# Later start for the prompt's expert-row gathers in the second sequence, with a shifted row budget

A Trainium2 kernel in raw Bass, reviewed for correctness before it was run.

## The reference

~~~python
import math
import jax, jax.numpy as jnp
from jax import lax
import numpy as np
D_MODEL = 1024
BATCH = 1
SEQ = 512
DEPTH = 1
DEC_BATCH = 1
DEC_SEQ = 512
PAST_LEN = 128
N_HEADS = 8
N_KV_HEADS = 2
Q_GROUP = N_HEADS // N_KV_HEADS
HEAD_DIM = 64
WINDOW = 128
ATTN_BLOCK = 128
ATTN_WIDTH = N_HEADS * HEAD_DIM
KV_WIDTH = N_KV_HEADS * HEAD_DIM
N_FOURIER_GROUPS = 8
FOURIER_GROUP_DIM = 64
FOURIER_WIDTH = N_FOURIER_GROUPS * FOURIER_GROUP_DIM
N_BRANCHES = 2
IN_WIDTH = FOURIER_WIDTH + ATTN_WIDTH + 2 * KV_WIDTH + N_BRANCHES * D_MODEL
PEER_HEADS = 8
PEER_NKEYS = 128
PEER_N_EXPERTS = PEER_NKEYS * PEER_NKEYS
PEER_TOPK = 16
PEER_KEY_DIM = 128
PEER_CHUNK = 128
PLE_DIM = 256
DEEPNORM_ALPHA = (2 * DEPTH) ** 0.25
DEEPNORM_BETA = (8 * DEPTH) ** -0.25
LN_EPS = 1e-5
NEG_INF = -1e30
kernel_name = 'hybrid_fnet_swa_peer_encoder'
def layer_norm(x, g, b):
    xf = x.astype(jnp.float32)
    mu = jnp.mean(xf, axis=-1, keepdims=True)
    var = jnp.mean(jnp.square(xf - mu), axis=-1, keepdims=True)
    y = (xf - mu) * lax.rsqrt(var + LN_EPS) * g.astype(jnp.float32) + b.astype(jnp.float32)
    return y.astype(x.dtype)
def alibi_slopes():
    h = jnp.arange(1, N_HEADS + 1, dtype=jnp.float32)
    return jnp.exp2(-8.0 * h / N_HEADS)
def fourier_mix(f):
    B, S, _ = f.shape
    fg = f.reshape(B, S, N_FOURIER_GROUPS, FOURIER_GROUP_DIM).astype(jnp.float32)
    out = jnp.fft.fftn(fg, axes=(1, 3), norm='ortho').real
    return out.reshape(B, S, FOURIER_WIDTH).astype(f.dtype)
def window_attention(q, k, v, sink):
    B, S, _ = q.shape
    nb = S // ATTN_BLOCK
    f32 = jnp.float32
    qb = q.reshape(B, nb, ATTN_BLOCK, N_KV_HEADS, Q_GROUP, HEAD_DIM).astype(f32)
    def neighbours(t):
        tp = jnp.pad(t.reshape(B, S, N_KV_HEADS, HEAD_DIM).astype(f32),
                     ((0, 0), (ATTN_BLOCK, ATTN_BLOCK), (0, 0), (0, 0)))
        tp = tp.reshape(B, nb + 2, ATTN_BLOCK, N_KV_HEADS, HEAD_DIM)
        return jnp.concatenate([tp[:, :-2], tp[:, 1:-1], tp[:, 2:]], axis=2)
    kb = neighbours(k)
    vb = neighbours(v)
    s = jnp.einsum('bnqkgd,bnskd->bnkgqs', qb, kb) * (HEAD_DIM ** -0.5)
    qi = jnp.arange(ATTN_BLOCK)
    kj = jnp.arange(3 * ATTN_BLOCK)
    rel = qi[:, None] + ATTN_BLOCK - kj[None, :]
    kpos = (jnp.arange(nb)[:, None] - 1) * ATTN_BLOCK + kj[None, :]
    valid = (jnp.abs(rel) <= WINDOW)[None] & ((kpos >= 0) & (kpos < S))[:, None, :]
    slopes = alibi_slopes().reshape(N_KV_HEADS, Q_GROUP)
    bias = -slopes[:, :, None, None] * jnp.abs(rel).astype(f32)[None, None]
    bias = jnp.where(valid[:, None, None], bias[None], NEG_INF)
    s = s + bias[None]
    sk = sink.astype(f32).reshape(N_KV_HEADS, Q_GROUP)[None, None, :, :, None]
    m = jnp.maximum(jnp.max(s, axis=-1), sk)
    pr = jnp.exp(s - m[..., None])
    denom = jnp.sum(pr, axis=-1) + jnp.exp(sk - m)
    o = jnp.einsum('bnkgqs,bnskd->bnkgqd', pr, vb) / denom[..., None]
    return o.transpose(0, 1, 4, 2, 3, 5).reshape(B, S, ATTN_WIDTH).astype(q.dtype)
def peer(x, w_q, keys, u, v):
    B, S, D = x.shape
    f32 = jnp.float32
    xt = x.reshape(-1, PEER_CHUNK, D)
    def chunk(xc):
        C = xc.shape[0]
        qh = (xc @ w_q).reshape(C, PEER_HEADS, 2, PEER_KEY_DIM).astype(f32)
        sc = jnp.einsum('chpd,hpnd->chpn', qh, keys.astype(f32))
        s1, i1 = lax.top_k(sc[:, :, 0], PEER_TOPK)
        s2, i2 = lax.top_k(sc[:, :, 1], PEER_TOPK)
        cand = (s1[..., :, None] + s2[..., None, :]).reshape(C, PEER_HEADS, PEER_TOPK * PEER_TOPK)
        cidx = (i1[..., :, None] * PEER_NKEYS + i2[..., None, :]).reshape(C, PEER_HEADS, PEER_TOPK * PEER_TOPK)
        fs, fi = lax.top_k(cand, PEER_TOPK)
        eidx = jnp.take_along_axis(cidx, fi, axis=-1)
        gate = jax.nn.softmax(fs, axis=-1)
        ue = u[eidx].astype(f32)
        act = jax.nn.gelu(jnp.einsum('cd,chkd->chk', xc.astype(f32), ue), approximate=False)
        ve = v[eidx].astype(f32)
        return jnp.einsum('chk,chkd->cd', gate * act, ve).astype(x.dtype)
    return lax.map(chunk, xt).reshape(B, S, D)
def encoder_layer(x, p, w_in, sink, w_fo, w_ao, w_out, ln1_g, ln1_b,
                  pq, pkeys, pu, pv, ple_wg, ple_wp, ln2_g, ln2_b):
    h = x @ w_in
    o0 = FOURIER_WIDTH
    o1 = o0 + ATTN_WIDTH
    o2 = o1 + KV_WIDTH
    o3 = o2 + KV_WIDTH
    f_in, q, k, v, g = h[..., :o0], h[..., o0:o1], h[..., o1:o2], h[..., o2:o3], h[..., o3:]
    f_branch = fourier_mix(f_in) @ w_fo
    a_branch = window_attention(q, k, v, sink) @ w_ao
    gates = jax.nn.sigmoid(g.astype(jnp.float32)).astype(x.dtype)
    merged = gates[..., :D_MODEL] * f_branch + gates[..., D_MODEL:] * a_branch
    x = layer_norm(DEEPNORM_ALPHA * x + merged @ w_out, ln1_g, ln1_b)
    cm = peer(x, pq, pkeys, pu, pv)
    ple = jax.nn.sigmoid((x @ ple_wg).astype(jnp.float32)).astype(x.dtype) * (p @ ple_wp)
    return layer_norm(DEEPNORM_ALPHA * x + cm + ple, ln2_g, ln2_b)
def trunk(x, p_all, emb_ln_g, emb_ln_b, w_in, attn_sink, w_fourier_out, w_attn_out, w_out,
          ln1_g, ln1_b, peer_w_q, peer_keys, peer_u, peer_v, ple_w_gate, ple_w_proj, ln2_g, ln2_b):
    x = layer_norm(x, emb_ln_g, emb_ln_b)
    for i in range(DEPTH):
        x = encoder_layer(x, p_all[i], w_in[i], attn_sink[i], w_fourier_out[i], w_attn_out[i],
                          w_out[i], ln1_g[i], ln1_b[i], peer_w_q[i], peer_keys[i], peer_u[i],
                          peer_v[i], ple_w_gate[i], ple_w_proj[i], ln2_g[i], ln2_b[i])
    return x
def setup_inputs(seed: int = 0) -> dict:
    key = jax.random.key(seed)
    ks = jax.random.split(key, 24)
    f32 = jnp.float32
    def nrm(k, shape, scale):
        return jax.random.normal(k, shape, f32) * scale
    return {
        'x_prompt': nrm(ks[0], (BATCH, SEQ, D_MODEL), 1.0),
        'x_sample': nrm(ks[1], (DEC_BATCH, DEC_SEQ, D_MODEL), 1.0),
        'p_prompt': nrm(ks[2], (DEPTH, BATCH, SEQ, PLE_DIM), 1.0),
        'p_sample': nrm(ks[3], (DEPTH, DEC_BATCH, DEC_SEQ, PLE_DIM), 1.0),
        'emb_ln_g': 1.0 + nrm(ks[4], (D_MODEL,), 0.02),
        'emb_ln_b': nrm(ks[5], (D_MODEL,), 0.02),
        'w_in': nrm(ks[6], (DEPTH, D_MODEL, IN_WIDTH), D_MODEL ** -0.5),
        'attn_sink': nrm(ks[7], (DEPTH, N_HEADS), 1.0),
        'w_fourier_out': nrm(ks[8], (DEPTH, FOURIER_WIDTH, D_MODEL), FOURIER_WIDTH ** -0.5),
        'w_attn_out': nrm(ks[9], (DEPTH, ATTN_WIDTH, D_MODEL), ATTN_WIDTH ** -0.5),
        'w_out': nrm(ks[10], (DEPTH, D_MODEL, D_MODEL), DEEPNORM_BETA * D_MODEL ** -0.5),
        'ln1_g': 1.0 + nrm(ks[11], (DEPTH, D_MODEL), 0.02),
        'ln1_b': nrm(ks[12], (DEPTH, D_MODEL), 0.02),
        'peer_w_q': nrm(ks[13], (DEPTH, D_MODEL, PEER_HEADS * 2 * PEER_KEY_DIM), D_MODEL ** -0.5),
        'peer_keys': nrm(ks[14], (DEPTH, PEER_HEADS, 2, PEER_NKEYS, PEER_KEY_DIM), PEER_KEY_DIM ** -0.5),
        'peer_u': nrm(ks[15], (DEPTH, PEER_N_EXPERTS, D_MODEL), D_MODEL ** -0.5),
        'peer_v': nrm(ks[16], (DEPTH, PEER_N_EXPERTS, D_MODEL), DEEPNORM_BETA),
        'ple_w_gate': nrm(ks[17], (DEPTH, D_MODEL, D_MODEL), D_MODEL ** -0.5),
        'ple_w_proj': nrm(ks[18], (DEPTH, PLE_DIM, D_MODEL), DEEPNORM_BETA * PLE_DIM ** -0.5),
        'ln2_g': 1.0 + nrm(ks[19], (DEPTH, D_MODEL), 0.02),
        'ln2_b': nrm(ks[20], (DEPTH, D_MODEL), 0.02),
    }
def reference(x_prompt, x_sample, p_prompt, p_sample, emb_ln_g, emb_ln_b, w_in, attn_sink,
              w_fourier_out, w_attn_out, w_out, ln1_g, ln1_b, peer_w_q, peer_keys, peer_u,
              peer_v, ple_w_gate, ple_w_proj, ln2_g, ln2_b):
    y_prompt = trunk(x_prompt, p_prompt, emb_ln_g, emb_ln_b, w_in, attn_sink, w_fourier_out,
                     w_attn_out, w_out, ln1_g, ln1_b, peer_w_q, peer_keys, peer_u, peer_v,
                     ple_w_gate, ple_w_proj, ln2_g, ln2_b)
    y_sample = trunk(x_sample, p_sample, emb_ln_g, emb_ln_b, w_in, attn_sink, w_fourier_out,
                     w_attn_out, w_out, ln1_g, ln1_b, peer_w_q, peer_keys, peer_u, peer_v,
                     ple_w_gate, ple_w_proj, ln2_g, ln2_b)
    return (y_prompt, y_sample)
_drawn_inputs = setup_inputs
def setup_inputs(seed=0):
    import zlib
    import numpy as np
    out = dict(_drawn_inputs(seed))
    spreads = {}
    factors = {'attn_sink': 6.114, 'ln2_g': 2.835, 'ln2_b': 2.949}
    for name, (base, spread) in spreads.items():
        noise = np.random.default_rng([zlib.crc32(name.encode()), seed]).standard_normal(out[name].shape)
        drawn = base * np.exp(spread * noise) if base else spread * noise
        out[name] = __import__('jax').numpy.asarray(drawn.astype(out[name].dtype))
    for name, factor in factors.items():
        out[name] = (out[name] * factor).astype(out[name].dtype)
    return out
~~~

## The kernel before

This version passed the check below.

Parts that the change does not touch are left out, as marked.

~~~python
from contextlib import ExitStack
import concourse.bass as bass
from concourse import mybir
F32 = mybir.dt.float32
F32R = mybir.dt.float32r
U32 = mybir.dt.uint32
ALU = mybir.AluOpType
ACT = mybir.ActivationFunctionType
AX_X = mybir.AxisListType.X
P = 128
SEQS = 2
T = 512
NT = T // P
D = 1024
KD = D // P
HEADS, KV_HEADS, HEAD_DIM = 8, 2, 64
Q_GROUP = HEADS // KV_HEADS
WINDOW = 128
FOURIER = 512
FT = FOURIER // P
GROUP_DIM = 64
PEER_HEADS, NKEYS, TOPK = 8, 128, 16
SIDES = 2 * PEER_HEADS
HK = PEER_HEADS * TOPK
PLE = 256
ALPHA = 2 ** 0.25
LN_EPS = 1e-5
NEG_INF = -1e30
LOWEST = -3.0e38
FQK_TILES = FT + FT + KV_HEADS
V_TILE = FQK_TILES
MERGE_AT = V_TILE + 1
OUT_AT = MERGE_AT + 3 * KD
QUERY_AT = OUT_AT + KD
PLE_AT = QUERY_AT + SIDES
LAYER_TILES = PLE_AT + 2 * (KD // 2 + 1)
EXPERT_TILES = NKEYS
STREAM = LAYER_TILES + EXPERT_TILES
OUTS = NT * 2
UNITS = NT * KV_HEADS
BATCH = 8
BATCHES = P // BATCH
EXPS_AT = [9, 20, 31, 42]
NORM_AT = 52
CHOICE_AT = [14, 27, 40, 53]
GATES_AT = 55
SPLIT_P_AT = 9
GATE_BATCHES = NT * BATCHES
PIECE = 32
PIECES = T // PIECE
PIECE_BATCHES = PIECE // BATCH
G_GROUP = 8
NORMS = [(0, 0), (0, 1), (1, 0), (1, 1), (0, 2), (1, 2)]
LN2_LOAD = 4
DEEP = 4
AHEAD = 6
GATHERS = NT * HK
ROWS_DEEP = 4
START_ROWS, UNIT_ROWS = 10, 2
GAP_ROWS, GAPS = 1, 10
BATCH_ROWS, LAST_ROWS = 2, 18
FIRST_VALUES = 18
PAIRS = 3
NORM_PROMPT_AT = 4
def rows_before(j):
    tiles = min(j, OUT_AT) - MERGE_AT + max(0, j - QUERY_AT)
    return START_ROWS + UNITS * UNIT_ROWS + 2 * tiles
def reloaded(n):
    return True
ROWS_LAYER = rows_before(LAYER_TILES - 1)
ROWS_CHOICE = ROWS_LAYER + NT * GAPS * GAP_ROWS
ROWS_GATES = ROWS_CHOICE + GATE_BATCHES * BATCH_ROWS + LAST_ROWS
FIRST_LOADS_AT = GATES_AT + GATE_BATCHES + 2
def rows_at(n):
    return ROWS_GATES + n * (GATHERS - ROWS_GATES) // EXPERT_TILES
def rows_at_choice(tt):
    return ROWS_LAYER + GAPS * GAP_ROWS * (tt + 1)
RELOADED = [n for n in range(EXPERT_TILES) if reloaded(n)]
MADE = [n for n in range(EXPERT_TILES) if not reloaded(n)]
def kept_before(n):
    return len([m for m in RELOADED if m < n and m % DEEP == n % DEEP])
def made_upto(n):
    return len([m for m in MADE if m <= n])
def rows_at_tile(n):
    gates = n - GATES_AT
    return ROWS_LAYER + GAPS * GAP_ROWS * NT * n // GATES_AT if gates < 0 else rows_at_batch(min(gates, GATE_BATCHES))
def rows_at_batch(batch):
    return ROWS_CHOICE + BATCH_ROWS * max(0, batch - 1)
assert SEQS == 2 and FIRST_LOADS_AT + DEEP < EXPERT_TILES and EXPERT_TILES % DEEP == 0
def nth_norm(s, which):
    return NORMS.index((s, which))
def key_tiles(blk):
    return [b for b in (blk - 1, blk, blk + 1) if 0 <= b < NT]
def encoder(nc, x, p_t, weights, u_t, v_rows, keys_t, sink, emb_g, emb_b, ln1_g, ln1_b, ln2_g, ln2_b,
            identity, key_iota, group_dft, token_dft, attn_bias, out):
    ln_params = [(emb_g, emb_b), (ln1_g, ln1_b), (ln2_g, ln2_b)]
    with ExitStack() as ctx:
        first_byte = 16512
        def at(name, kb, shape, dt=F32):
            return nc.alloc_sbuf_tensor_at(name, shape, dt, offset=first_byte + int(kb * 1024))
        def sem(name):
            return ctx.enter_context(nc.semaphore(name))
        act_dram = nc.dram_tensor("act_dram", (SEQS, NKEYS, P, T), F32, kind="Internal").ap()
        g_dram = nc.dram_tensor("g_dram", (PIECES, P, NKEYS, PIECE), F32, kind="Internal").ap()
        pair_dram = nc.dram_tensor("pair_dram", (LAYER_TILES, P, 2, D), F32, kind="Internal").ap()
        lo_dram = nc.dram_tensor("lo_dram", (NKEYS, P, D), F32, kind="Internal").ap()
        start_dram = nc.dram_tensor("start_dram", (NT, P, D), F32, kind="Internal").ap()
        resid_dram = nc.dram_tensor("resid_dram", (NT, P, D), F32, kind="Internal").ap()
        values = act_dram[0].rearrange("i j t -> (i j t)").rearrange("(n a) -> n a", a=1)
        ident = at("ident", 0, [P, P])
        iota = at("iota", 0.5, [P, P])
        sinks = at("sinks", 1, [P, HEADS])
        bn = at("bn", 1.0625, [P, NT, 2, 6])
        mv = at("mv", 1.25, [P, NT, 2])
        var_eps = at("var_eps", 1.3125, [P, NT])
        std = at("std", 1.34375, [P, NT])
        rstd = at("rstd", 1.375, [P, NT])
        token = at("token", 1.40625, [P, NT])
        gate_s = at("gate_s", 1.4375, [P, PEER_HEADS])
        gate_r = at("gate_r", 1.46875, [P, PEER_HEADS])
        scratch = at("scratch", 1.5, [P, P])
        ln_gb = at("ln_gb", 2, [P, 2, D])
        xt_hi = at("xt_hi", 10, [P, KD, T], F32R)
        xt_lo = at("xt_lo", 26, [P, KD, T], F32R)
        w_raw = at("w_raw", 42, [P, 2, D])
        w_hi = at("w_hi", 50, [P, 2, D], F32R)
        w_lo = at("w_lo", 58, [P, 2, D], F32R)
        pair = at("pair", 42, [P, PAIRS, 2, D], F32R)
        u_lo_at = [42, 46, 62, 58]
        u_lo = [at(f"u_lo{k}", kb, [P, D], F32R) for k, kb in enumerate(u_lo_at)]
        resid0 = at("resid0", 66, [P, NT, D])
        v_row = at("v_row", 66, [P, ROWS_DEEP, D])
        acc = at("acc", 82, [P, 2, D])
        row_i = at("row_i", 90, [P, NT, HK], U32)
        value_i = at("value_i", 92, [P, NT, HK], U32)
        value = at("value", 94, [P, NT, HK])
        share = at("share", 96, [P, NT, HK])
        fm_hi0, fm_lo0 = at("fm_hi0", 82, [P, FT, T], F32R), at("fm_lo0", 90, [P, FT, T], F32R)
        o_hi0, o_lo0 = at("o_hi0", 98, [P, FT, T], F32R), at("o_lo0", 106, [P, FT, T], F32R)
        fm1, o1 = at("fm1", 98, [P, FT, T]), at("o1", 106, [P, FT, T])
        fm_lo1, o_lo1 = at("fm_lo1", 183, [P, FT, T], F32R), at("o_lo1", 98, [P, FT, T], F32R)
        fm_hi1, o_hi1 = at("fm_hi1", 167, [P, FT, T], F32R), at("o_hi1", 175, [P, FT, T], F32R)
        pq = at("pq", 114, [P, NT, 2, FOURIER])
        dft = at("dft", 130, [P, 2, NT, T])
        m_hi, m_lo = at("m_hi", 114, [P, KD, T], F32R), at("m_lo", 130, [P, KD, T], F32R)
        gdft = at("gdft", 146, [P, 2 * P])
        fqk = at("fqk", 147, [P, 2 * FT, T])
        k_half = at("k_half", 163, [P, KV_HEADS, 2, T])
        v_t = at("v_t", 171, [P, T])
        v_dup = at("v_dup", 173, [P, NT, KV_HEADS, 2, HEAD_DIM])
        bias = at("bias", 177, [P, HEADS, 3 * P])
        probs = at("probs", 189, [P, 2, Q_GROUP, 3 * P])
        probs_t = at("probs_t", 201, [P, 3, Q_GROUP * P])
        row_max, neg_max, sink_ex, row_sum, row_inv = (
            at(n, 207 + k / 32, [P, 2, Q_GROUP]) for k, n in enumerate(("row_max", "neg_max", "sink_ex", "row_sum", "row_inv")))
        sig = at("sig", 147, [P, 2, 2, T])
        gated = at("gated", 155, [P, 2, 2, T])
        merged = at("merged", 163, [P, 2, T])
        keys = at("keys", 98, [P, SIDES, NKEYS])
        q_t = at("q_t", 106, [P, 2, T])
        pt_raw = at("pt_raw", 110, [P, 2, T])
        pt_hi = at("pt_hi", 114, [P, 2, T], F32R)
        pt_lo = at("pt_lo", 118, [P, 2, T], F32R)
        sig_p = at("sig_p", 123, [P, NT, T])
        rest_sc = at("rest_sc", 98, [P, SIDES, NKEYS])
        pair_sc = at("pair_sc", 106, [P, PEER_HEADS, TOPK * TOPK])
        chosen = at("chosen", 114, [P, 3, HK])
        top_v = at("top_v", 115.5, [P, SIDES, TOPK])
        top_i = at("top_i", 116.5, [P, SIDES, TOPK], U32)
        top_f = at("top_f", 117.5, [P, SIDES, TOPK])
        fin_v = at("fin_v", 118.5, [P, PEER_HEADS, TOPK])
        fin_i = at("fin_i", 119, [P, HK], U32)
        pos_i = at("pos_i", 119.5, [P, 2, HK], U32)
        pos_f = at("pos_f", 120.5, [P, 2, HK])
# ... lines 175 to 192 left out
        ps = ctx.enter_context(nc.psum_tensor("ps", [P, 8, T], F32))
# ... lines 194 to 248 left out
        def slot_free(m):
            return m + 1
        def made(m):
            return m + 3
        def landed(m, slot):
# ... lines 254 to 259 left out
        def _(sp):
# ... lines 261 to 269 left out
            def load_layer(s, first, last):
                for j in range(first, last):
                    if s:
                        sp.wait_ge(w_used, made(STREAM + j - PAIRS))
                        load_pair(j)
                    else:
# ... lines 276 to 304 left out
            for s in range(SEQS):
                base, mu = s * STREAM, s * STREAM + LAYER_TILES
                if s == 0:
                    for tt in range(NT):
# ... lines 309 to 312 left out
                else:
                    load_layer(s, PAIRS, 8)
                    sp.wait_ge(w_lo_made[1], made(base - 1))
                    sp.wait_ge(row_i_made, NT)
                    for slot in range(DEEP):
# ... lines 318 to 328 left out
                load_layer(s, MERGE_AT + 6, QUERY_AT + 2)
                sp.wait_ge(w_used, made(base + QUERY_AT - 1))
                sp.wait_ge(m_lo_made, 2 + KD * (s + 1))
                sp.dma_start(keys[:], keys_t).then_inc(keys_in, 16)
# ... lines 333 to 336 left out
                if s == 0:
                    for j in (LAYER_TILES - 2, LAYER_TILES - 1):
                        sp.wait_ge(w_lo_made[1], made(j))
                        keep_w(j)
                    sp.wait_ge(ple_added, 2)
# ... lines 342 to 346 left out
                    for n in range(EXPERT_TILES):
                        sp.wait_ge(w_lo_made[0], made(mu + n))
                        sp.wait_ge(w_lo_made[1], made(mu + n))
                        if n + DEEP < EXPERT_TILES:
                            load_u(n + DEEP)
# ... lines 352 to 358 left out
                    for k in range(2):
                        if kept_before(EXPERT_TILES + k):
                            sp.wait_ge(u_lo_stored[k], 16 * kept_before(EXPERT_TILES + k))
                    sp.wait_ge(w_used, made(mu + EXPERT_TILES - DEEP + 1))
                    for slot in range(2):
                        sp.wait_ge(w_kept[slot], 16 + 32 * len(range(slot, LAYER_TILES, 2)))
                    load_pair(0)
                    sp.wait_ge(w_used, made(mu + EXPERT_TILES - 1))
                    load_pair(1)
                    for k in range(2, DEEP):
# ... lines 369 to 372 left out
                else:
                    for k in range(DEEP):
                        sp.wait_ge(w_used, made(mu - 3 if k < 2 else mu - 1))
                        if reloaded(k):
                            sp.dma_start(u_lo[k][:].bitcast(F32), lo_dram[k]).then_inc(u_lo_back[k], 16)
                    load_ln(LN2_LOAD)
                    for n in range(EXPERT_TILES):
                        sp.wait_ge(w_hi_made, STREAM + n + 1)
                        if not reloaded(n):
                            sp.wait_ge(w_lo_made[1], 2 + STREAM + made_upto(n))
                        if n + DEEP < EXPERT_TILES:
                            load_u(n + DEEP)
                        if n + DEEP in RELOADED:
                            sp.wait_ge(w_used, made(mu + n))
                            sp.dma_start(u_lo[n % DEEP][:].bitcast(F32), lo_dram[n + DEEP]).then_inc(u_lo_back[n % DEEP], 16)
                        if n + DEEP >= EXPERT_TILES:
# ... lines 389 to 409 left out
        def _(act):
# ... lines 411 to 443 left out
            for s in range(SEQS):
                base = s * STREAM
                if s == 0:
                    norm(0, turns=0, splits=((1, 0, 0), (2, 0, 1)))
# ... lines 448 to 450 left out
                def fqk_out(n, j):
                    m = base + j
                    if not isinstance(n, int) or n + j:
                        split_w(s, n + m + 1, (m + 1) % 2)
                    act.wait_ge(w_used, made(n + m))
                    act.activation(fqk[:, bass.ds(n + j, 1), :].rearrange("p a t -> p (a t)"), ps[:, 4 + j, :], ACT.Copy).then_inc(fqk_copied, 1)
                for j in range(2):
# ... lines 458 to 462 left out
                for g in range(KV_HEADS):
                    m = base + 2 * FT + g
                    split_w(s, m + 1, (m + 1) % 2)
                    act.wait_ge(w_used, made(m))
                    for odd in range(2):
                        rows = slice(64 * odd, 64 * odd + 64)
                        a = act.activation(k_half[rows, g, odd, :], ps[rows, 4 + g, :], ACT.Copy)
                    a.then_inc(fqk_copied, 1)
                split_w(s, base + V_TILE + 1, (base + V_TILE + 1) % 2)
                act.wait_ge(w_used, made(base + V_TILE))
                act.activation(v_t[:], ps[:, 3, :], ACT.Copy).then_inc(v_t_copied, 1)
                def exps(u):
# ... lines 475 to 516 left out
                for i in range(KD // 2):
                    for j in range(2):
                        m = base + MERGE_AT + 3 * j
                        for gate in range(2):
                            split_w(s, 6 * i + m + gate + 1, (m + gate + 1) % 2)
                            act.wait_ge(w_used, made(6 * i + m + gate))
                            if gate == 0:
                                act.wait_ge(m_lo_made, s * KD + 2 * i + j + 1)
# ... lines 525 to 531 left out
                def query(n, j):
                    m = base + QUERY_AT + j
                    if not isinstance(n, int) or n + j:
                        split_w(s, m + 1 + n, (m + 1) % 2)
                    act.wait_ge(w_used, made(m + n))
                    act.wait_ge(key_ps, SIDES * s + n + j + 1)
                    act.activation(q_t[:, j, :], ps[:, 4 + j, :], ACT.Copy).then_inc(q_copied, 1)
# ... lines 539 to 556 left out
                def split_u(n):
                    slot = n % DEEP
                    act.wait_ge(u_in[slot], deep_landed(e0 + n, slot))
                    if s and n < 2:
                        act.wait_ge(w_used, made(mu - 2))
                    else:
                        act.wait_ge(w_used, slot_free(mu + n))
# ... lines 564 to 567 left out
                for half in range(2):
                    m = base + PLE_AT + 5 * half
                    for k in range(5):
# ... lines 571 to 574 left out
                        if k == 4:
                            act.wait_ge(w_used, made(m + k - 1))
                            if half:
                                act.wait_ge(ple_added, 2 * s + 1)
                            act.activation(sig_p[:], ps[:, 0:4, :], ACT.Sigmoid).then_inc(sig_p_made, 1)
                def gelu(n):
                    slot = n % DEEP
                    act.wait_ge(w_used, made(mu + n))
                    act.wait_ge(act_stored[slot], deep_landed(e0 + n, slot))
                    act.activation(act_t[:, slot, :], ps[:, n % 2, :], ACT.Gelu).then_inc(act_made, 1)
# ... lines 585 to 598 left out
                def chosen_out(tt):
                    act.wait_ge(chosen_ps, tt + 1)
                    act.activation(all_t[:, :, cols_of(tt)], ps[:, 2, 0:3 * P].rearrange("p (a t) -> p a t", a=3), ACT.Copy).then_inc(chosen_copied, 1)
                def gates_out(batch):
                    piece, left = divmod(batch, PIECE_BATCHES)
                    act.wait_ge(hot_used, 2 + batch + 1)
                    if piece >= 2 and left == 0:
                        act.wait_ge(g_stored, 16 * (piece - 1))
                    for half in range(2):
                        t0 = BATCH * left + 4 * half
                        act.activation(g_tile[:, piece % 2, :, t0:t0 + 4].rearrange("p i t -> p t i"),
                                       ps[:, 4 + 2 * (batch % 2) + half, :].rearrange("p (t i) -> p t i", t=4), ACT.Copy).then_inc(g_copied, 1)
                def split_v(n):
                    act.wait_ge(v_in[n % DEEP], 16 * (n // DEEP + 1))
                    if n < 2:
                        act.wait_ge(w_used, made(mu + EXPERT_TILES - 2 + n))
                    else:
                        act.wait_ge(down_done, n - 1)
                    act.activation(w_hi[:, n % 2, :], u_raw[:, n % DEEP, :], ACT.Copy).then_inc(v_hi_made, 1)
                    act.wait_ge(ga_made, n + 1)
                    act.activation(a_hi[:, n % 2, :], ga[:, n % 2, :], ACT.Copy).then_inc(a_hi_made, 1)
                prompt_norms = 0
                for n in range(EXPERT_TILES):
                    if n + 1 < EXPERT_TILES:
                        split_u(n + 1)
                    if n == EXPERT_TILES - 1:
                        split_v(0)
                    gelu(n)
                    if n == FIRST_LOADS_AT:
                        act.wait_ge(g_stored, 16 * PIECES)
                        for group in range(2):
                            rows = slice(group * G_GROUP, (group + 1) * G_GROUP)
                            act.dma_start(g_in[group][:], g_dram[:, :, rows, :].rearrange("c j i t -> j c i t")).then_inc(g_back[group], 16)
                    if n == NORM_PROMPT_AT:
                        deviation(4, prompt_norms)
                        prompt_norms += 1
                    for tt in range(NT):
                        if n == CHOICE_AT[tt] - 3:
                            gate_exps(tt)
                        if n == CHOICE_AT[tt]:
                            chosen_out(tt)
                            if rows_at_choice(tt) >= HK * (prompt_norms + 1):
                                deviation(4, prompt_norms)
                                prompt_norms += 1
                    batch = n - GATES_AT
                    if 0 <= batch < GATE_BATCHES:
                        gates_out(batch)
                        if rows_at_batch(batch) >= HK * (prompt_norms + 1):
                            deviation(4, prompt_norms)
                            prompt_norms += 1
                for n in range(EXPERT_TILES):
                    if n:
                        split_v(n)
                    if rows_at(n) >= HK * (prompt_norms + 1):
                        deviation(4, prompt_norms)
                        prompt_norms += 1
                while prompt_norms < NT:
                    deviation(4, prompt_norms)
                    prompt_norms += 1
                norm(5)
        @block.gpsimd
        def _(pool):
            for half in range(2):
                pool.sem_inc(w_lo_made[half], 2)
            def split(lo, hi, raw):
                for half in range(2):
                    here = slice(half * T, (half + 1) * T)
                    pool.tensor_tensor(lo[:, here], raw[:, here], hi[:, here].bitcast(F32), ALU.subtract).then_inc(w_lo_made[half], 1)
            def split_w(m, slot):
                pool.wait_ge(w_hi_made, m + 1)
                split(w_lo[:, slot, :], w_hi[:, slot, :], w_raw[:, slot, :])
            with pool.Fori(0, LAYER_TILES // 2) as i:
                for j in range(2):
                    split_w(2 * i + j, j)
            split_w(LAYER_TILES - 1, (LAYER_TILES - 1) % 2)
            pool.wait_ge(w_lo_made[1], made(LAYER_TILES - 1))
            for n in range(EXPERT_TILES):
                m = LAYER_TILES + n
                pool.wait_ge(w_hi_made, m + 1)
                if n >= DEEP and reloaded(n - DEEP):
                    pool.wait_ge(u_lo_stored[n % DEEP], 16 * kept_before(n))
                split(u_lo[n % DEEP][:], w_hi[:, m % 2, :], u_raw[:, n % DEEP, :])
            def fetch_acc(tt):
                pool.dma_start(acc[:, tt % 2, :], resid_dram[tt]).then_inc(acc_in[tt % 2], 16)
            def store_prompt(tt):
                pool.wait_ge(ln_done, NT * 4 + tt + 1)
                pool.dma_start(out[0, cols_of(tt), :], acc[:, tt % 2, :]).then_inc(prompt_stored[tt], 16)
            rows_asked, values_asked = 0, 0
            def fetch_value():
                nonlocal values_asked
                if values_asked == GATHERS:
                    return
                tt, k = divmod(values_asked, HK)
                pool.indirect_dma_start(out=value[:, tt, k:k + 1], out_offset=None, in_=values,
                                        in_offset=bass.IndirectOffsetOnAxis(ap=value_i[:, tt, k:k + 1], axis=0)).then_inc(value_in[k // TOPK], 16)
                values_asked += 1
            def fetch_rows(upto):
                nonlocal rows_asked
                while rows_asked < upto:
                    i = rows_asked
                    tt, k = divmod(i, HK)
                    if i >= ROWS_DEEP:
                        pool.wait_ge(row_taken, i - ROWS_DEEP + 1)
                    if tt and k == 24:
                        store_prompt(tt - 1)
                    if tt >= 1 and k == 40 and tt + 1 < NT:
                        pool.wait_ge(prompt_stored[tt - 1], 16)
                        fetch_acc(tt + 1)
                    pool.indirect_dma_start(out=v_row[:, i % ROWS_DEEP, :], out_offset=None, in_=v_rows,
                                            in_offset=bass.IndirectOffsetOnAxis(ap=row_i[:, tt, k:k + 1], axis=0)).then_inc(row_in[i % ROWS_DEEP], 16)
                    fetch_value()
                    rows_asked += 1
            for slot in range(DEEP):
                pool.wait_ge(act_stored[slot], 16 + 16 // DEEP * EXPERT_TILES)
            pool.wait_ge(row_i_made, NT)
            for _ in range(FIRST_VALUES):
                fetch_value()
            pool.wait_ge(resid_stored, 16 * NT)
            for tt in range(2):
                fetch_acc(tt)
            for n in MADE:
                m = STREAM + LAYER_TILES + n
                fetch_rows(rows_at_tile(n))
                pool.wait_ge(w_hi_made, STREAM + n + 1)
                split(u_lo[n % DEEP][:], w_hi[:, m % 2, :], u_raw[:, n % DEEP, :])
            fetch_rows(GATHERS)
            store_prompt(NT - 1)
            for tt in range(NT):
                pool.wait_ge(prompt_stored[tt], 16)
        @block.vector
        def _(dve):
            dve.sem_inc(m_lo_made, 2)
            dve.sem_inc(key_copied, 2)
            def statistics(tt, half, there):
                dve.bn_stats(bn[:, tt, half, :], there[:, half * T:(half + 1) * T])
            def variance(tt):
                dve.drain()
                dve.bn_aggr(mv[:, tt, :], bn[:, tt, :, :].rearrange("p a b -> p (a b)"))
                dve.drain()
                dve.tensor_scalar(var_eps[:, tt:tt + 1], mv[:, tt, 1:2], LN_EPS, None, ALU.add).then_inc(var_made, 1)
            def normalised(nth, tt, there):
                dve.wait_ge(std_made, NT * nth + tt + 1)
                dve.reciprocal(rstd[:, tt:tt + 1], std[:, tt:tt + 1])
                dve.wait_ge(gb_in, gb_loaded(nth))
                dve.scalar_tensor_tensor(out=there, in0=there, scalar=mv[:, tt, 0:1], in1=ln_gb[:, 0, :], op0=ALU.subtract, op1=ALU.mult)
                dve.drain()
                dve.scalar_tensor_tensor(out=there, in0=there, scalar=rstd[:, tt:tt + 1], in1=ln_gb[:, 1, :],
                                         op0=ALU.mult, op1=ALU.add).then_inc(ln_done, 1)
            def turn(nth, tt):
                for n in (2 * tt, 2 * tt + 1):
                    dve.wait_ge(xt_hi_made, 2 * NT * nth + n + 1)
                    there = (slice(None), slice(4 * (n % 2), 4 * (n % 2) + 4), cols_of(tt))
                    dve.tensor_tensor(xt_lo[there], ps[:, n % 4, :].rearrange("p (k t) -> p k t", k=4),
                                      xt_hi[there].bitcast(F32), ALU.subtract).then_inc(xt_lo_made, 1)
            def norm(nth, prepare, where, turns=None):
                prepare(0)
                variance(0)
                for tt in range(NT):
                    if tt + 1 < NT:
                        prepare(tt + 1)
                        variance(tt + 1)
                    normalised(nth, tt, where[:, tt, :])
                    if turns is not None and tt:
                        turn(turns, tt - 1)
                if turns is not None:
                    turn(turns, NT - 1)
            rows_done = 0
            def add_rows(count):
                nonlocal rows_done
                for i in range(rows_done, min(rows_done + count, GATHERS)):
                    tt, k = divmod(i, HK)
                    there = acc[:, tt % 2, :]
                    if k % TOPK == 0:
                        dve.wait_ge(value_in[k // TOPK], 16 * TOPK * (tt + 1))
                        dve.tensor_tensor(share[:, tt, k:k + TOPK], share[:, tt, k:k + TOPK], value[:, tt, k:k + TOPK], ALU.mult)
                    if k == 0:
                        dve.wait_ge(acc_in[tt % 2], 16 * (tt // 2 + 1))
                    if k == 12 and tt:
                        normalised(4, tt - 1, acc[:, (tt - 1) % 2, :])
                    dve.wait_ge(row_in[i % ROWS_DEEP], 16 * (i // ROWS_DEEP + 1))
                    dve.drain()
                    dve.scalar_tensor_tensor(out=there, in0=v_row[:, i % ROWS_DEEP, :], scalar=share[:, tt, k:k + 1], in1=there,
                                             op0=ALU.mult, op1=ALU.add).then_inc(row_taken, 1)
                    if k == HK - 1:
                        dve.drain()
                        for half in range(2):
                            statistics(tt, half, there)
                        variance(tt)
                rows_done = min(rows_done + count, GATHERS)
            def add_rows_before(j):
                add_rows(rows_before(j) - rows_done)
            def choose(s, tt, gap):
                scores_t = score[:, tt, :, :]
                for r in range(SIDES):
                    dve.max(out=top_v[:, r, 0:8], in_=scores_t[:, r, :])
                add_rows(gap)
                dve.drain()
                for half in range(2):
                    for r in range(half * SIDES // 2, (half + 1) * SIDES // 2):
                        dve.max_index(out=top_i[:, r, 0:8], in_max=top_v[:, r, 0:8], in_values=scores_t[:, r, :])
                        dve.match_replace(out=rest_sc[:, r, :], in_to_replace=top_v[:, r, 0:8], in_values=scores_t[:, r, :], imm_value=LOWEST)
                    add_rows(gap)
                dve.drain()
                for r in range(SIDES):
                    dve.max(out=top_v[:, r, 8:16], in_=rest_sc[:, r, :])
                add_rows(gap)
                dve.drain()
                for r in range(SIDES):
                    dve.max_index(out=top_i[:, r, 8:16], in_max=top_v[:, r, 8:16], in_values=rest_sc[:, r, :])
                add_rows(gap)
                pairs = top_v[:, :, :].rearrange("p (h c) k -> p h c k", c=2)
                dve.tensor_tensor(pair_sc[:].rearrange("p h (a b) -> p h a b", a=TOPK),
                                  pairs[:, :, 0, :].unsqueeze(3).to_broadcast([P, PEER_HEADS, TOPK, TOPK]),
                                  pairs[:, :, 1, :].unsqueeze(2).to_broadcast([P, PEER_HEADS, TOPK, TOPK]), ALU.add)
                dve.drain()
                dve.tensor_copy(top_f[:], top_i[:])
                rest_pairs = rest_sc[:].rearrange("p (h a) n -> p h (a n)", a=2)
                for h in range(PEER_HEADS):
                    dve.max(out=fin_v[:, h, 0:8], in_=pair_sc[:, h, :])
                add_rows(gap)
                dve.drain()
                for h in range(PEER_HEADS):
                    dve.max_index(out=fin_i[:, 16 * h:16 * h + 8], in_max=fin_v[:, h, 0:8], in_values=pair_sc[:, h, :])
                    dve.match_replace(out=rest_pairs[:, h, :], in_to_replace=fin_v[:, h, 0:8], in_values=pair_sc[:, h, :], imm_value=LOWEST)
                add_rows(gap)
                dve.drain()
                for h in range(PEER_HEADS):
                    dve.max(out=fin_v[:, h, 8:16], in_=rest_pairs[:, h, :])
                add_rows(gap)
                dve.drain()
                for h in range(PEER_HEADS):
# ... lines 830 to 870 left out
            for s in range(SEQS):
                base = s * STREAM
                held = resid[s]
                def input_in(tt):
# ... lines 875 to 930 left out
                if s:
                    add_rows(START_ROWS)
                dve.wait_ge(mix_in, 32 * (s + 1))
                scores(0)
# ... lines 935 to 937 left out
                for u in range(UNITS):
# ... lines 939 to 943 left out
                    if s:
                        add_rows(UNIT_ROWS)
                    if u % 2 and s == 0:
                        c = u // 2
# ... lines 948 to 958 left out
                def merge(n, j):
                    m = base + MERGE_AT + 3 * j
                    dve.wait_ge(w_used, made(3 * n + m + 2))
                    dve.wait_ge(sig_made, 2 * KD * s + 2 * n + 2 * j + 2)
                    for gate in range(2):
# ... lines 964 to 980 left out
                def mixed_in(tt, half):
                    if s and half and tt < NT - 1:
                        dve.wait_ge(mixed_ps, tt + 1)
                    elif half:
                        dve.wait_ge(w_used, made(base + OUT_AT + 7))
                    there = held[:, tt, half * T:(half + 1) * T]
                    dve.scalar_tensor_tensor(out=there, in0=there, scalar=ALPHA, in1=ps[:, 4 * half + tt, :], op0=ALU.mult, op1=ALU.add)
                    dve.drain()
                    statistics(tt, half, held[:, tt, :])
                dve.wait_ge(w_used, made(base + OUT_AT + 3))
                for tt in range(NT):
                    mixed_in(tt, 0)
# ... lines 993 to 1014 left out
                for half in range(2):
                    m = base + PLE_AT + 5 * half
                    if s:
                        add_rows_before(PLE_AT + 5 * half + 4)
                    dve.wait_ge(w_used, made(m + 4))
                    dve.wait_ge(sig_p_made, 2 * s + half + 1)
                    for tt in range(NT):
# ... lines 1022 to 1081 left out
        def _(pe):
# ... lines 1083 to 1089 left out
            def large(s, m, slot):
                return pair[:, (m - STREAM) % PAIRS, 0, :] if s else w_hi[:, slot, :]
            def small(s, m, slot):
                return pair[:, (m - STREAM) % PAIRS, 1, :] if s else w_lo[:, slot, :]
            def arrived(s, m, half):
                if s:
                    pe.wait_ge(pair_in[(m - STREAM) % PAIRS], 16 * ((m - STREAM) // PAIRS + 1))
                else:
                    pe.wait_ge(w_lo_made[half], made(m))
            def columns(where, s, m, slot, act_hi, act_lo, k0=0, kn=KD):
                for k in range(kn):
# ... lines 1101 to 1154 left out
            for s in range(SEQS):
                base = s * STREAM
                if s:
                    pe.wait_ge(act_made, 2 + EXPERT_TILES)
# ... lines 1159 to 1168 left out
                else:
                    for n in range(2, FQK_TILES):
                        fqk_in(n - n % 2, n % 2)
                m = base + V_TILE
                columns(ps[:, 3, :], s, m, m % 2, xt_hi, xt_lo).then_inc(w_used, 1)
                def scores(u):
# ... lines 1175 to 1311 left out
                if s == 0:
                    for n in range(EXPERT_TILES):
                        m, lo = mu + n, u_lo[n % DEEP][:]
                        pe.wait_ge(act_made, n + 1)
                        for k in range(KD):
                            if k % (KD // 2) == 0:
                                pe.wait_ge(w_lo_made[k // (KD // 2)], made(m))
                            w = slice(k * P, (k + 1) * P)
                            mm = three(ps[:, n % 2, :], w_hi[:, m % 2, w], lo[:, w], xt_hi[:, k, :], xt_lo[:, k, :], k == 0, k == KD - 1)
# ... lines 1321 to 1328 left out
            for n in range(EXPERT_TILES):
# ... lines 1330 to 1333 left out
                pe.wait_ge(act_made, EXPERT_TILES + n + 1)
                pe.wait_ge(w_hi_made, STREAM + n + 1)
                if reloaded(n):
                    pe.wait_ge(u_lo_back[slot], 16 * (kept_before(n) + 1))
                else:
                    for half in range(2):
                        pe.wait_ge(w_lo_made[half], 2 + STREAM + made_upto(n))
                if 0 <= batch < GATE_BATCHES:
                    pe.wait_ge(hot_made, batch + 1)
# ... lines 1343 to 1409 left out
def kernel(x_prompt, x_sample, p_prompt, p_sample, emb_ln_g, emb_ln_b, w_in, attn_sink, w_fourier_out, w_attn_out,
# ... lines 1411 to 1431 left out
    args = [nc.dram_tensor(name, a.shape, mybir.dt.from_np(a.dtype), kind="ExternalInput").ap() for name, a in arrays.items()]
    out = nc.dram_tensor("out_y", (SEQS, T, D), F32, kind="ExternalOutput").ap()
# ... lines 1434 to 1437 left out
~~~

## The change

The prompt's expert-value rows are gathered by Pool and summed by the Vector engine while the sample runs through its own layer. The change holds Pool's value and row gathers back until the sample's Fourier, query and key projections have left the PE, so that they do not compete with the first weight loads. The Vector engine accordingly adds no rows before the attention scores, and `START_ROWS` goes from 10 to 0. Every later row target derives from that constant and moves with it.

~~~diff
--- before.py
+++ after.py
@@ -55,9 +55,9 @@
 DEEP = 4
 AHEAD = 6
 GATHERS = NT * HK
 ROWS_DEEP = 4
-START_ROWS, UNIT_ROWS = 10, 2
+START_ROWS, UNIT_ROWS = 0, 2
 GAP_ROWS, GAPS = 1, 10
 BATCH_ROWS, LAST_ROWS = 2, 18
 FIRST_VALUES = 18
 PAIRS = 3
@@ -710,8 +710,9 @@
                     rows_asked += 1
             for slot in range(DEEP):
                 pool.wait_ge(act_stored[slot], 16 + 16 // DEEP * EXPERT_TILES)
             pool.wait_ge(row_i_made, NT)
+            pool.wait_ge(w_used, made(STREAM + V_TILE - 1))
             for _ in range(FIRST_VALUES):
                 fetch_value()
             pool.wait_ge(resid_stored, 16 * NT)
             for tt in range(2):
~~~

## The check

The check is the build for the chip, then a run in the instruction-level simulator with its race detector on. The run must end, and the outputs must be finite and agree with the reference within bounds. The ways it can end:

A. it passes
B. a data race: two accesses to the same memory (SBUF, PSUM or DRAM) that nothing orders, a PSUM bank conflict among them
C. a semaphore race: a wait that different increments can meet, or an increment or clear that is not ordered with a wait and can change what the wait sees
D. deadlock or hang: instructions wait on each other for ever, whether the build finds the cycle, the simulator stops, or the run times out
E. NaN or inf turns up in an output or on the way
F. wrong values: finite, but they differ from the reference by more than the check allows
G. a read of memory that was never written or still holds another tile's data, or an access out of bounds
H. the build refuses the kernel: no space, an operand or instruction that the hardware rules do not allow, or a check of the builder such as low-precision accumulation
I. the chip stops the program with an error

## The review, before the run

**Pool's new wait.** `pool.wait_ge(w_used, made(STREAM + V_TILE - 1))` is a wait for 197 + 9 + 3 = 209, which is met when the sample's last key tile is done. The visible waits on the way to that tile include `pair_in`, `act_made`, `w_used`, `w_lo_made`, `u_lo_stored`, `w_kept` and the `ps` evacuations. SP's `row_i_made` wait is fed in the first sequence. None of these needs a gather, so this wait closes no cycle. It is a monotone `>=` wait on PE's counter, so it adds no semaphore race.

**Buffers.** `v_row` overlays `resid0`, and `pool.wait_ge(resid_stored, 16 * NT)` still comes before the first row. `acc`, `value` and the row slots keep `acc_in`, `value_in`, `row_in` and `row_taken`. Gathers only start later. DVE loses one indirect route to `act_stored` before `scores(0)`, the one through Pool's gathers. A hidden overlay could have relied on it, but nothing visible does.

**Value lead.** 18 values are asked for first, and row 0 needs 16 in `value_in[0]`. This is unchanged.

**Row totals.** `LAYER_TILES` is 69. `rows_before(68)` is START_ROWS + 16 + 2·(24 + 25).

| | before | after |
|---|---|---|
| ROWS_LAYER | 124 | 114 |
| after choice of block 0 | 134 | 124 |
| after choice of block 1 | 144 | 134 |
| ROWS_CHOICE | 164 | 154 |
| ROWS_GATES | 310 | 300 |

**Later norms.** Deviations 1 to 3 are placed by `rows_at_batch`, `rows_at` and the final `while`, so they move with the totals. Row 256 is now covered at batch 52 (154 + 2·51 = 256). DVE needs that deviation at row 268, around batch 58, still inside the 64 batches. Row 384 is covered at n = 51 of the down loop. These are safe.

**First prompt norm: the least trusted place.** ACT does not derive this one from the totals:

`if n == NORM_PROMPT_AT: deviation(4, prompt_norms)`, with `NORM_PROMPT_AT = 4`.

It needs `var_made` for block 0 of norm 4. DVE raises that only at `if k == HK - 1`, after the 128th row. DVE enters the choice having added `ROWS_LAYER` rows and adds one per gap, ten gaps per block.

- Before: 124 rows at entry, so the 128th falls in the fourth gap of block 0's choice. That is ahead of the final top-k and of any need for gate exponentials. ACT's wait at n = 4 was satisfiable.
- After: 114 at entry and 124 when block 0's choice is finished. The 128th falls in the fourth gap of block 1's choice.

ACT issues `gate_exps(0)` at `n == CHOICE_AT[tt] - 3`, which is n = 11, behind the blocked n = 4. DVE must turn those exponentials into normalised gates (`gate_s`, `gate_r`, `chosen`) before PE can transpose them for `chosen_out(0)` at n = 14. The tail of `choose` is not shown. However, `chosen` is a single buffer, and three tiles between exponentials and transpose fit a wait at the end of each block's choice.

If so, ACT at n = 4 waits for row 128. DVE stands in block 0 with at most 124 rows, waiting for exponentials that ACT issues at n = 11. PE stops soon after, because gelu no longer drains its `ps` banks. Pool stops because `row_taken` no longer advances, and SP stops behind them. As the Trainium skill's "Trainium Architecture — The Big Picture" says, each engine has its own instruction stream and synchronises only by semaphore. ACT therefore cannot skip ahead to the exponentials.

The escape would be a `choose` that defers block 0's gate normalisation until after the fourth gap of block 1. The visible structure does not suggest that.

**Numerics, shapes, build.** The rows, their order and the arithmetic are unchanged. No new allocation, operand or access pattern appears. All 512 rows are still asked for and added.

Chances: A 0.13, B 0.03, C 0.01, D 0.80, E 0.005, F 0.01, G 0.01, H 0.003, I 0.002.

Forecast: D.

## The result

The version deadlocked.

~~~text
DeadlockException: Deadlock detected!
simulate(): machine quiescent with 7 timeline(s) still parked — deadlock:
  core 0 I-12425: parked on SemWait { wait: SyncWait { sync_type: semaphore, id: 181, ant_name: Some("gate_e_made"), wait_mode: sem_ge_imm, wait_value: Some(5), wait_reg: None }, receive_overhead_ns: 7 }
  core 0 I-12426: parked on DeviceAcquire { device: Engine { engine: DVE, component: WAIT_STAGE }, role: OTHER, parts: DeviceParts { mask: 65535, mode: 0 } }
  core 0 I-1446: parked on SemWait { wait: SyncWait { sync_type: semaphore, id: 203, ant_name: Some("act_made"), wait_mode: sem_ge_imm, wait_value: Some(136), wait_reg: None }, receive_overhead_ns: 0 }
  core 0 I-22908: parked on SemWait { wait: SyncWait { sync_type: semaphore, id: 121, ant_name: Some("w_hi_made"), wait_mode: sem_ge_imm, wait_value: Some(204), wait_reg: None }, receive_overhead_ns: 12 }
  core 0 I-4579: parked on SemWait { wait: SyncWait { sync_type: semaphore, id: 139, ant_name: Some("var_made"), wait_mode: sem_ge_imm, wait_value: Some(17), wait_reg: None }, receive_overhead_ns: 8 }
  core 0 I-4581: parked on DeviceAcquire { device: Engine { engine: Activation, component: WAIT_STAGE }, role: OTHER, parts: DeviceParts { mask: 65535, mode: 0 } }
  core 0 I-7686: parked on SemWait { wait: SyncWait { sync_type: semaphore, id: 198, ant_name: Some("row_taken"), wait_mode: sem_ge_imm, wait_value: Some(125), wait_reg: None }, receive_overhead_ns: 8 }
  Core 0: ACT waits for DVE, DVE waits for ACT.
  The program has branches, so an instruction said to be still to come may never run.
  Core 0: ACT is stuck at I-4579 (Activation, kernel.py:426): var_made (Sem139) is 16 and must be >= 17. DVE I-12514 (TensorScalarPtr, kernel.py:739) would add 1, but comes 85 instructions after I-12425, where DVE is stuck; 7 more instructions would add to it.
  Core 0: DVE is stuck at I-12425 (TensorReduce, kernel.py:854): gate_e_made (Sem181) is 4 and must be >= 5. ACT I-4623 (Activation, kernel.py:587) would add 1, but comes 31 instructions after I-4579, where ACT is stuck; 3 more instructions would add to it.
  Core 0: PE is stuck at I-22908 (EventSemaphore, just before kernel.py:1088): w_hi_made (Sem121) is 203 and must be >= 204. ACT I-4582 (Activation, kernel.py:567) would add 1, but comes 2 instructions after I-4579, where ACT is stuck; 121 more instructions would add to it.
[cut]
~~~

## The repair

A later version passed the same check. Against the failing version:

~~~diff
--- before.py
+++ after.py
@@ -50,24 +50,24 @@
 PIECES = T // PIECE
 PIECE_BATCHES = PIECE // BATCH
 G_GROUP = 8
 NORMS = [(0, 0), (0, 1), (1, 0), (1, 1), (0, 2), (1, 2)]
 LN2_LOAD = 4
 DEEP = 4
 AHEAD = 6
 GATHERS = NT * HK
 ROWS_DEEP = 4
-START_ROWS, UNIT_ROWS = 0, 2
+START_ROWS, UNIT_ROWS = 0, 3
 GAP_ROWS, GAPS = 1, 10
 BATCH_ROWS, LAST_ROWS = 2, 18
 FIRST_VALUES = 18
 PAIRS = 3
-NORM_PROMPT_AT = 4
+NORM_PROMPT_AT = 12
 def rows_before(j):
     tiles = min(j, OUT_AT) - MERGE_AT + max(0, j - QUERY_AT)
     return START_ROWS + UNITS * UNIT_ROWS + 2 * tiles
 def reloaded(n):
     return True
 ROWS_LAYER = rows_before(LAYER_TILES - 1)
 ROWS_CHOICE = ROWS_LAYER + NT * GAPS * GAP_ROWS
 ROWS_GATES = ROWS_CHOICE + GATE_BATCHES * BATCH_ROWS + LAST_ROWS
 FIRST_LOADS_AT = GATES_AT + GATE_BATCHES + 2
~~~

## Which parts matter

Each of these was run through the same check:

- only the part of the repair at lines 59 to 59 (from `START_ROWS, UNIT_ROWS = 0, 2`) of the failing version: passed the check
- only the part of the repair at lines 64 to 64 (from `NORM_PROMPT_AT = 4`) of the failing version: passed the check

## Why

**The lines.** The fault lies between two constants. `START_ROWS, UNIT_ROWS = 0, 2` lowers the number of rows DVE has added when it enters the sample's first choice. `NORM_PROMPT_AT = 4` leaves ACT's first prompt deviation at expert tile 4, wherever the rows then stand.

**The arithmetic.** `rows_before(LAYER_TILES - 1)` is START_ROWS + 8·UNIT_ROWS + 2·(24 + 25). It was 10 + 16 + 98 = 124 and becomes 114. Each block's choice adds ten more rows. `variance(0)` for the prompt runs only at `if k == HK - 1`, which is the 128th row. That row used to fall in the fourth gap of block 0's choice. It now falls in the fourth gap of block 1's, because block 0 ends with 124.

**Code order.**
- DVE: its wait on `gate_e_made` comes first. The instruction that would raise `var_made` comes 85 instructions later.
- ACT: its wait on `var_made` comes first, in `if n == NORM_PROMPT_AT: deviation(4, prompt_norms)`. The instruction that would raise `gate_e_made` comes 31 instructions later. It is in `gate_exps(0)`, at n = `CHOICE_AT[0] - 3` = 11.

So each engine waits for an increment that the other has placed behind its own wait.

**The message fits number by number.**
- `var_made` is 16 and must be 17, which is `NT * 4 + 1`: four norms are finished and none of norm 4.
- `gate_e_made` is 4 and must be 5: the first sequence made four, so the missing one is the sample's block 0.
- Pool is parked on `row_taken` at 125. That is its wait for the row of index 128, the 129th, since 128 − 4 + 1 = 125. The row of index 127 had needed 124, so exactly 124 rows were taken: 114 plus all ten gaps of block 0.
- PE needs `w_hi_made` at 204 and finds 203, or 197 + 6. ACT had split tiles 0 to 5, which is where it stands during n = 4.

PE and Pool are downstream of the cycle between ACT and DVE.

**The repair.** Each part alone passed the check, so either one breaks the cycle.
- `UNIT_ROWS` 3: DVE enters with 0 + 24 + 98 = 122 rows. The 128th falls in the sixth gap of block 0's choice, ahead of the gate wait, which follows the tenth. The increment now precedes DVE's wait.
- `NORM_PROMPT_AT = 12`: ACT issues `gate_exps(0)` at n = 11, before it waits. DVE finishes block 0 and reaches row 128 in block 1's choice. A value of 11 would not do by the code, because the norm test stands before the `gate_exps` test in the same trip (not run).

Both parts cure the order; no wait or increment is removed. Together they leave slack on both sides.

**Not the cause.** Pool's new wait, `pool.wait_ge(w_used, made(STREAM + V_TILE - 1))`, stays in both single-part runs and both pass. `START_ROWS` of 0 stays too. In the failing version it does harm together with `UNIT_ROWS` of 2 and a prompt norm placed before `gate_exps(0)`.

**Not settled.** The end of `choose` is left out, so the exact place of the gate wait is known only from the message and the row count. Restoring `START_ROWS` to 10 with Pool's new wait in place was not run.

## On a chip

A chip would hang as well, because both waits are real semaphore waits in two in-order instruction streams and neither increment can be reached. This rests on the code and on the Trainium skill's "Debugging Trainium Hangs", which names unsatisfiable semaphore waits as a cause of kernel hangs; no chip run is shown.

## The review in hindsight

The review was right, in the letter and in the mechanism. The step that decided it was to list every row target that follows the constant and then ask which one does not: "ACT does not derive this one from the totals". It then placed the 128th row, "in the fourth gap of block 1's choice", and compared ACT's n = 4 with `gate_exps(0)` at n = 11. The message agrees: 124 rows were taken when DVE stopped, ACT had made 203 splits as at n = 4, and `gate_e_made` lacked the sample's block 0.

The one assumption about the cycle that it left open, that DVE waits for the exponentials at the end of each block's choice, sat in lines left out. It was marked as open, and the run closed it for block 0.

There is a small flaw in the side effects. The review said "PE stops soon after, because gelu no longer drains its `ps` banks". PE in fact stopped on `w_hi_made` at 204, the split of tile 6. The visible PE waits show this. At n = 6 PE asks `act_made` for `EXPERT_TILES + n + 1` = 135. The message has another waiter for `act_made` at 136, and PE itself is past that point. It then asks `w_hi_made` for `STREAM + n + 1` = 204, which ACT has not made. The cycle itself does not depend on this.

## What to carry to other kernels

When a constant that paces one engine's work changes, list every place on other engines that waits for a milestone of that work, and look for any written as a fixed trip number. For each such wait, recompute where the milestone now falls. Then check in code order that the engine producing it needs nothing, directly or through a third engine, that the waiting engine issues later. Here either moving the milestone earlier or moving the wait later was enough to pass the check.
